# A change to a kernel

A Trainium2 kernel in Tile. Each change is traced through the code before it is run; then its result is given, and at the end why.

## The inputs

From the reference program:

~~~python
D_MODEL = 1024
BATCH = 1
SEQ = 2048
DEPTH = 1
PLE_DIM = 256
MLA_HEADS = 4
QK_NOPE_DIM = 128
QK_ROPE_DIM = 64
QK_HEAD_DIM = QK_NOPE_DIM + QK_ROPE_DIM
V_HEAD_DIM = 128
Q_LORA_RANK = 256
KV_LORA_RANK = 128
ROPE_THETA = 10000.0
MLA_WIDTH = MLA_HEADS * V_HEAD_DIM
Q_BLOCK = 128
MLSTM_HEADS = 4
MLSTM_HEAD_DIM = 128
MLSTM_WIDTH = MLSTM_HEADS * MLSTM_HEAD_DIM
CONV_WIDTH = 4
CHUNK = 64
D_MIX = MLA_WIDTH + MLSTM_WIDTH
IN_SIZES = (Q_LORA_RANK, KV_LORA_RANK, QK_ROPE_DIM, MLSTM_WIDTH, MLSTM_WIDTH, MLSTM_WIDTH, MLSTM_WIDTH, MLSTM_HEADS, MLSTM_HEADS)
D_IN = sum(IN_SIZES)
D_FF = ((8 * D_MODEL + 3 * 256 - 1) // (3 * 256)) * 256
EPS = 1e-6
kernel_name = "hymba_mla_mlstm_layer"
_drawn_inputs = setup_inputs
def setup_inputs(seed: int = 0) -> dict:
    key = jax.random.key(seed)
    ks = jax.random.split(key, 26)
    f32 = jnp.float32
    def nrm(k, shape, scale):
        return jax.random.normal(k, shape, f32) * scale
    def gain(k, shape):
        return 1.0 + 0.05 * jax.random.normal(k, shape, f32)
    L = DEPTH
    x = nrm(ks[0], (BATCH, SEQ, D_MODEL), 1.0)
    p = nrm(ks[1], (DEPTH, BATCH, SEQ, PLE_DIM), 1.0)
    offset = jax.random.randint(ks[2], (BATCH, 1), 0, 1024, dtype=jnp.int32)
    positions = (offset + jnp.arange(SEQ, dtype=jnp.int32)[None, :]).astype(jnp.int32)
    return {
        "x": x,
        "p": p,
        "positions": positions,
        "attn_pre_norm": gain(ks[3], (L, D_MODEL)),
        "attn_post_norm": gain(ks[4], (L, D_MODEL)),
        "w_in": nrm(ks[5], (L, D_MODEL, D_IN), D_MODEL ** -0.5),
        "q_norm": gain(ks[6], (L, Q_LORA_RANK)),
        "kv_norm": gain(ks[7], (L, KV_LORA_RANK)),
        "w_uq": nrm(ks[8], (L, Q_LORA_RANK, MLA_HEADS * QK_HEAD_DIM), Q_LORA_RANK ** -0.5),
        "w_ukv": nrm(ks[9], (L, KV_LORA_RANK, MLA_HEADS * (QK_NOPE_DIM + V_HEAD_DIM)), KV_LORA_RANK ** -0.5),
        "conv_w": nrm(ks[10], (L, CONV_WIDTH, 2 * MLSTM_WIDTH), CONV_WIDTH ** -0.5),
        "conv_b": nrm(ks[11], (L, 2 * MLSTM_WIDTH), 0.02),
        "gate_bias_i": nrm(ks[12], (L, MLSTM_HEADS), 0.1),
        "gate_bias_f": 3.0 + nrm(ks[13], (L, MLSTM_HEADS), 0.5),
        "mlstm_norm": gain(ks[14], (L, MLSTM_WIDTH)),
        "w_out": nrm(ks[15], (L, D_MIX, D_MODEL), D_MIX ** -0.5),
        "ffn_pre_norm": gain(ks[16], (L, D_MODEL)),
        "ffn_post_norm": gain(ks[17], (L, D_MODEL)),
        "w_gate": nrm(ks[18], (L, D_MODEL, D_FF), D_MODEL ** -0.5),
        "w_up": nrm(ks[19], (L, D_MODEL, D_FF), D_MODEL ** -0.5),
        "w_down": nrm(ks[20], (L, D_FF, D_MODEL), D_FF ** -0.5),
        "w_ple_proj": nrm(ks[21], (L, PLE_DIM, D_MODEL), PLE_DIM ** -0.5),
        "w_ple_gate": nrm(ks[22], (L, D_MODEL, D_MODEL), D_MODEL ** -0.5),
    }
def setup_inputs(seed=0):
    import zlib
    import numpy as np
    out = dict(_drawn_inputs(seed))
    spreads = {}
    factors = {'q_norm': 7.204,
     'kv_norm': 4.168,
     'conv_b': 28.607,
     'gate_bias_i': 200.0,
     'gate_bias_f': 30.832,
     'mlstm_norm': 8.0}
    for name, (base, spread) in spreads.items():
        noise = np.random.default_rng([zlib.crc32(name.encode()), seed]).standard_normal(out[name].shape)
        drawn = base * np.exp(spread * noise) if base else spread * noise
        out[name] = __import__('jax').numpy.asarray(drawn.astype(out[name].dtype))
    for name, factor in factors.items():
        out[name] = (out[name] * factor).astype(out[name].dtype)
    return out
~~~

## The kernel

This version passes the check below. Parts that the changes do not touch are left out, as marked.

~~~python
import functools
import math
from contextlib import ExitStack
import concourse.bass as bass
import concourse.tile as tile
from concourse import mybir
F32 = mybir.dt.float32
F32R = mybir.dt.float32r
I32 = mybir.dt.int32
AF = mybir.ActivationFunctionType
ALU = mybir.AluOpType
AX = mybir.AxisListType
# ... lines 13 to 15 left out
D = 1024
T = 2048
TB = 512
NB = T // TB
KD = D // P
# ... lines 21 to 34 left out
SHARED = dict(acc=6, tt=2, sq=1, ld=5, wr=4, st=2, xh=28, xl=28, wh=7, wl=7)
OWN = dict(raw=4, ct=7, ppl=5, ao=2, mq=2)
# ... lines 37 to 40 left out
def two_pi_parts():
# ... lines 42 to 45 left out
    for _ in range(6):
        e = math.floor(math.log2(float(rest)))
        step = Fraction(2) ** (e - 10)
        part = (rest // step) * step
        parts.append(float(part))
        rest -= part
    return parts
class Layer:
# ... lines 54 to 59 stand in the diff
    def tl(self, name, dt=F32):
        pool = self.shared if name in SHARED else self.g
        return pool.tile([P, TB + 3 if name == "raw" else TB], dt, name=name, bufs=SHARED.get(name) or OWN[name])
    def setup(self):
        nc, a = self.nc, self.a
        c = self.const = self.pool(self.ctx, "const")
        self.ones = c.tile([P, 1], F32, name="ones")
# ... lines 67 to 70 left out
        self.shared = self.pool(self.ctx, "tiles")
# ... lines 72 to 97 left out
        self.q_r = [dt([2, P, TB], F32, name=f"q_r{b}") for b in range(NB)]
        self.k_r = [dt([64, TB], F32, name=f"k_r{b}") for b in range(NB)]
        self.mix = [dt([2 * H, P, TB], F32, name=f"mix{b}") for b in range(NB)]
        self.y1 = [dt([KD, P, TB], F32, name=f"y1_{b}") for b in range(NB)]
        self.h1 = [dt([KD, P, TB], F32, name=f"h1_{b}") for b in range(NB)]
        self.h1op = [dt([7, P, TB], F32, name=f"h1op{k}") for k in range(4)]
        self.hfop = [[dt([7, P, TB], F32, name=f"hfop{i}_{m}") for m in range(KF // 2)] for i in range(2)]
# ... lines 105 to 111 stand in the diff
    def split(self, src, hi, lo, hi_eng="act", lo_eng="dve"):
        if hi_eng == "act":
            self.nc.scalar.copy(out=hi, in_=src)
        else:
            self.nc.vector.tensor_copy(out=hi, in_=src)
        self.tt(lo_eng, lo, src, hi.bitcast(F32), ALU.subtract)
    def mm3(self, out, w, x, start, stop, onto=False):
# ... lines 119 to 122 left out
    def rsqrt(self, pool, name, m, shape, v=None):
# ... lines 124 to 127 left out
        for _ in range(3):
# ... lines 129 to 137 left out
    def rms_begin(self, pool, acc, n, name="nrm"):
        nc = self.nc
        st = self.aux()
        for j in range(4):
            nc.tensor.matmul(st[:, j:j + 1], acc[:, j * P:(j + 1) * P], self.rmean[n], start=True, stop=True)
# ... lines 143 to 145 left out
    def along(self, ps, y):
        for j in range(4):
            self.nc.tensor.transpose(ps[:, j * P:(j + 1) * P], y[:, j:j + 1].broadcast_to([P, P]), self.ident)
    def rms_end(self, y, tag="acc"):
# ... lines 150 to 152 left out
        self.nc.scalar.copy(out=r, in_=rb)
        return r
    def defer(self, f, hooks=1):
        self.later.append([hooks, f])
    def rms_later(self, acc, n, then, hooks=1, lag=0):
        def begin():
            y = self.rms_begin(self.g, acc, n)
            f = lambda: then(self.rms_end(y))
            for _ in range(lag):
                f = lambda f=f: self.soon.append(f)
            self.soon.append(f)
        if hooks == int(hooks):
            self.defer(begin, hooks)
        else:
            self.defer(lambda: self.soon.append(begin), int(hooks))
    def run_later(self):
        due = []
        for x in self.later:
            x[0] -= 1
            if x[0] <= 0:
                due.append(x)
        self.later = [x for x in self.later if x[0] > 0]
        for _, f in due:
            f()
    def run_soon(self):
        todo, self.soon = self.soon, []
        for f in todo:
            f()
    def last(self, engine):
        engine = getattr(mybir.EngineType, engine)
        return next(i for i in reversed(self.nc.cur_bb.bb.instructions) if i.engine == engine)
    def after(self, engine):
        return self.tc.issue_after(self.last(engine))
    def behind(self):
        return self.after("PE")
    @staticmethod
    def spaced(steps, n):
        return [f for x in steps for f in [x] + (n - 1) * [lambda: None]]
    def tick(self):
# ... lines 192 to 197 stand in the diff
        self.marks = self.marks[-SLACK - 1:]
        mark = self.marks[0] if self.marks else None
        return ExitStack() if mark is None else self.tc.issue_after(mark)
    def bank(self):
        return self.ps.tile([P, TB], F32, name="ps")
    def aux(self):
        return self.psx.tile([P, TB], F32, name="psx")
    def square_sum(self, acc, src, first, eng="dve", tag="sq"):
        nc = self.nc
        if first:
            nc.scalar.activation(out=acc, in_=src, func=AF.Square)
            return
        sq = self.tl(tag)
        nc.scalar.activation(out=sq, in_=src, func=AF.Square)
        self.tt(eng, acc, acc, sq, ALU.add)
    def acc_tile(self):
        return self.tl("acc")
    def load(self, src, alt=False, tag=None, n=TB):
        t = self.tl(tag or ("ct" if alt else "ld"))
        self.nc.sync.dma_start(out=t[:, :n], in_=src)
        return t
    def x_pair(self, src, lo_eng="dve"):
        hi = self.tl("xh", F32R)
        lo = self.tl("xl", F32R)
        self.split(src, hi, lo, "act", lo_eng)
        return hi, lo
    def w_pair(self, src, n=TB, lo_eng="dve"):
        hi = self.tl("wh", F32R)
# ... lines 226 to 233 stand in the diff
        st = self.xs = {}
        self.raws = {}
        self.ops = [[] for _ in range(7)]
        for n, k in enumerate(LEAD):
            x = self.raws[k] = get(k, 0, "ct" if n > 5 else "xl" if n % 2 else "xh")
            st[k, 0] = self.x_pair(x, "dve")
            self.ops[0 if k < 4 else 2].append(st[k, 0])
    def lead_second(self, get):
        ops, raws, st, tt = self.ops, self.raws, self.xs, self.tt
        late = {}
        def straight(kk):
            for k in (kk, 4 + kk):
                x = late[k] = get(k, 1, None)
                st[k, 1] = self.x_pair(x, "dve")
            ops[6].append(st[4 + kk, 1])
        def sums(kk):
            b11, b12, b21, b22 = raws[kk], late[kk], raws[4 + kk], late[4 + kk]
# ... lines 251 to 253 left out
            ops[1].append(self.x_pair(t2, "dve"))
            tt("dve", b12, b22, b12, ALU.subtract)
            ops[3].append(self.x_pair(b12, "dve"))
            ops[4].append(self.x_pair(t1))
            tt("dve", b21, b21, t2, ALU.subtract)
            ops[5].append(self.x_pair(b21))
        for n, (f, kk) in enumerate(((straight, 0), (straight, 1), (sums, 0), (straight, 2), (sums, 1), (straight, 3),
                                     (sums, 2), (sums, 3))):
# ... lines 262 to 266 left out
        return ops
    def w_ops(self, w1, w2, first):
        tt = self.tt
        a11, a12 = self.w_load(w1[:, 0:512]), self.w_load(w1[:, 512:1024])
        a21, a22 = self.w_load(w2[:, 0:512]), self.w_load(w2[:, 512:1024])
# ... lines 272 to 275 left out
        o0 = self.w_pair(a11)
        o2 = self.w_pair(a12)
        tt("dve", s2, s1, a11, ALU.subtract)
        def sixth():
            tt("dve", a12, a12, s2, ALU.subtract)
            return self.w_pair(a12)
        if first:
            o6 = sixth()
        o1 = self.w_pair(s2)
        o4 = self.w_pair(s1)
        tt("dve", a21, a11, a21, ALU.subtract)
        o3 = self.w_pair(a21)
        o5 = self.w_pair(a22)
        if not first:
            o6 = sixth()
        return [o0, o1, o2, o3, o4, o5, o6]
    def w_sum(self, w1, w2, n, dst):
        tt = self.tt
        a11, a12, a21, a22 = (self.load(w[:, z * n:(z + 1) * n], n=n)[:, :n] for w in (w1, w2) for z in range(2))
        s1, s2 = (self.tl("tt")[:, :n] for _ in range(2))
        tt("dve", s1, a21, a22, ALU.add)
        tt("dve", s2, s1, a11, ALU.subtract)
        tt("dve", a21, a11, a21, ALU.subtract)
        s4 = self.tl("sq")[:, :n]
        tt("dve", s4, a12, s2, ALU.subtract)
        for i, x in enumerate((a11, s2, a12, a21, s1, a22, s4)):
            self.nc.sync.dma_start(out=dst[i][:, :n], in_=x)
    def fed(self, hi, lo, src, n=TB):
        hi, lo = self.tl(hi, F32R), self.tl(lo, F32R)
        raw = lo.bitcast(F32)[:, :n]
        self.nc.sync.dma_start(out=raw, in_=src)
        self.nc.scalar.copy(out=hi[:, :n], in_=raw)
        self.tt("dve", lo[:, :n], raw, hi[:, :n].bitcast(F32), ALU.subtract)
        return hi, lo
    def w_fed(self, src, n):
        o = {i: self.fed("wh", "wl", src[i][:, :n], n) for i in FED}
        return [o[i] for i in range(7)]
    def x_sums(self, b11, b12, b21, b22, dst, t3, t4):
        tt, dma = self.tt, self.nc.sync.dma_start
# ... lines 315 to 319 left out
        dma(out=dst[4], in_=t1)
        tt("dve", t2, b22, t1, ALU.subtract)
        dma(out=dst[1], in_=t2)
        tt("dve", t3, b22, b12, ALU.subtract)
        dma(out=dst[3], in_=t3)
        tt("dve", t4, b21, t2, ALU.subtract)
        dma(out=dst[5], in_=t4)
# ... lines 327 to 337 stand in the diff
        seq = [(jb, j) for jb in jobs for j in range(1 if jb["lead"] else 0, len(jb["pairs"]))]
        after = dict(zip(map(id, jobs), jobs[1:]))
# ... lines 340 to 346 stand in the diff
                    if self.side:
                        self.side.pop(0)()
                    self.run_soon()
                    self.run_later()
            jb["xo"][i] = [self.fed("xh", "xl", src) for src in jb["feed"](i)]
        def step(m, i, bank, first=True):
            jb, j = seq[m]
            wo, xo, n = state[m]["w"], jb["xo"], jb["n"]
            with ExitStack() if order[0] is None else self.tc.issue_after(order[0]):
                for kk in range(n):
                    with self.paced():
                        s = slice(kk * P, (kk + 1) * P)
                        self.mm3(bank, (wo[i][0][:, s], wo[i][1][:, s]), xo[i][kk], first and kk == 0, kk == n - 1,
                                 not first)
            order[0] = self.last("PE")
            if id(jb) in after and j == len(jb["pairs"]) - 1:
                feed(after[id(jb)], i)
            with self.behind():
                self.tick()
                if i in (1, 3):
                    self.run_soon()
                if i == 4:
                    self.run_later()
        def part(m, i, t, bank):
            jb, j = seq[m]
            if not jb["sums"]:
                c = self.tl("ct")
                nc.scalar.copy(out=c, in_=bank)
                state[m][i, t] = c
                return
            kind, tiles = jb["sums"]
            if kind == "first" and (j, i, t) not in tiles:
                c = tiles[j, i, t] = self.tl("wr" if j == 0 else "ppl" if j == 1 or (j, i, t) == (3, 1, 0) else "ct")
                nc.scalar.copy(out=c, in_=bank)
# ... lines 381 to 383 left out
        def whole(m, i, t, bank):
            jb, j = seq[m]
            if jb["sums"]:
                part(m, i, t, bank)
                if jb["sums"][0] == "last":
                    jb["emit"](j, i, t, jb["sums"][1].pop((j, i, t)))
                return
            x = state[m].pop((i, t), None)
            c = jb["place"] and jb["place"](j, i, t)
            if c is None:
                c = self.tl("ct") if x is None else x
            if x is None:
                nc.scalar.copy(out=c, in_=bank)
            else:
                tt("dve", c, bank, x, ALU.add)
            out = state[m]["out"]
            out.append((i, t, c))
            if jb["late"]:
                if len(out) == 4:
                    for i, t, c in out:
                        jb["emit"](j, i, t, c)
            else:
# ... lines 406 to 413 stand in the diff
            part(m, 0, 0, s["a"])
        def p2(m):
            bank = self.bank()
            step(m, 2, bank)
            whole(m, 0, 0, bank)
        def p6(m):
            step(m, 1, state[m]["a"], False)
# ... lines 421 to 449 left out
        for m in range(1, final + 1):
# ... lines 451 to 459 left out
            with self.behind():
                self.run_soon()
                self.run_later()
        p5(final)
        whole(final, 1, 1, state[final]["b"])
        p4(final)
        p3(final)
# ... lines 467 to 478 stand in the diff
                s = slice(k % 4 * P, (k % 4 + 1) * P)
                for i in range(2):
                    wh, wl = w[i, k // 4]
                    with self.paced():
                        self.mm3(ps[i], (wh[:, s], wl[:, s]), xs[k, t], n == 0, n == KD - 1)
                with self.behind():
                    if n not in (4, 7):
                        self.tick()
                    if n == 5:
                        self.run_soon()
                    if n == 7:
                        self.run_later()
            for i in (1, 0) if t else (0, 1):
                c = place and place(0, i, t)
                if c is None:
                    c = self.tl("ct")
                nc.scalar.copy(out=c, in_=ps[i])
                emit(0, i, t, c)
    def plain_ops(self, get):
        xs = {}
        for k in range(KD):
            for t in range(2):
                xs[k, t] = self.x_pair(get(k, t))
        return xs
    def plain(self, xs, w, emit):
        nc = self.nc
        for n in range(KD):
            ps = [self.bank() for _ in range(2)]
            for k0 in (0, 4):
                wh, wl = self.w_pair(self.w_load(w(n, k0)), lo_eng="dve")
                for k in range(k0, k0 + 4):
                    s = slice((k - k0) * P, (k - k0 + 1) * P)
                    for t in range(2):
                        self.mm3(ps[t], (wh[:, s], wl[:, s]), xs[k, t], k == 0, k == KD - 1)
                with self.behind():
                    self.run_soon()
                    if k0:
                        self.run_later()
            for t in range(2):
                emit(n, t, ps[t])
    def phase1(self):
        nc, a, V = self.nc, self.a, self.vecs
        st = ExitStack()
        with st:
            self.g = self.pool(st, "inp")
            self.ps = self.pool(st, "ps", bufs=8 - PSX, space=PSUM)
# ... lines 525 to 527 left out
            self.side = list(self.rope_steps())
# ... lines 529 to 531 left out
            x0, rs = self.lead(unit)
            def next_x(k, t, alt=False, tag=None):
                return self.load(a["xT"][k, :, (2 + t) * TB:(3 + t) * TB], alt, tag)
            scale = {}
            def next_stats():
                for t in range(2):
                    acc = self.acc_tile()
                    for k in range(KD):
                        self.square_sum(acc, next_x(k, t), k == 0, "dve")
                        yield
                    self.rms_later(acc, 1024, lambda r, t=t: scale.__setitem__(t, r), lag=3)
            self.lead_second(lambda k, t, tag: unit(x0[k, t], k, rs[t]))
            last = self.last("DVE")
            rest, self.side = self.side, []
            def behind(f):
                with self.tc.issue_after(last):
                    f()
            self.side = [lambda f=f: behind(f) for f in rest] + 21 * [lambda: None] + self.keys_values(0) + self.query_weights()
            halo = self.project(0, self.ops, None, next_stats(), self.xs)
            self.until(lambda: 1 in scale)
            get = lambda k, t, tag: unit(next_x(k, t, k >= 4, tag), k, scale[t])
            self.lead_first(get)
            self.lead_second(get)
            self.project(1, self.ops, halo, None, self.xs)
    def lead(self, unit):
        nc, a, g, V = self.nc, self.a, self.g, self.vecs
        w, n = {}, 4
        def weight(i, o):
            raw = self.w_load(a["w_in"][i][:, o * 512:(o + 1) * 512])
            if (i, o) == (3, 1):
                hi, lo = (self.tl("ct", F32R) for _ in range(2))
                self.split(raw, hi, lo, "act", "dve")
                return hi, lo
            return self.w_pair(raw, lo_eng="dve")
        pair = [(self.tl("xh", F32R), self.tl("xl", F32R)) for _ in range(KD)]
        rs, x0 = {}, {}
        rows = (7, 17, 13, 16, 6), (0, 4, 10, 2, 11, 12), (1, 5, 14, 3, 15)
        for name, at in zip(("ld", "xh", "xl"), rows):
            for i in at:
                x0[i % 10, i // 10] = self.tl(name)
        ps, acc, y = {}, {}, {}
        got = []
        def arrive(t, k):
# ... lines 575 to 577 left out
            got.append(self.last("SP"))
            if k == 0:
                acc[t] = self.tl("ct")
            if k or t:
                self.square_sum(acc[t], x, k == 0, tag="acc")
        def begin(t):
            y[t] = self.rms_begin(g, acc[t], 1024)
        def end(t):
            rs[t] = self.rms_end(y[t])
        def finish(t):
            for i in (2, 3, 0, 1):
                c = self.tl("ct")
                nc.vector.tensor_tensor(c, ps[t][i], rs[t], ALU.mult)
                self.latent(0, i, t, c)
        first = lambda: self.lead_first(lambda k, t, tag: unit(x0[k, t], k, rs[t]))
        todo = {(1, 1): lambda: (end(0), finish(0)), (1, 3): lambda: (begin(1), first()), (1, 5): lambda: end(1)}
        for t in range(2):
            ps[t] = [self.bank() for _ in range(n)]
            if t:
                for k in range(KD):
                    arrive(t, k)
                begin(0)
            for k in range(KD):
# ... lines 601 to 603 left out
                hi, lo = pair[k]
                nc.scalar.activation(out=hi, in_=x, func=AF.Copy, scale=V[:, k:k + 1])
                nc.vector.scalar_tensor_tensor(lo, x, V[:, k:k + 1], hi.bitcast(F32), ALU.mult, ALU.subtract)
                for i in range(n):
                    if t == 0 and k % 4 == 0:
                        w[i, k // 4] = weight(i, k // 4)
                        if (i, k) == (0, 0):
                            self.square_sum(acc[t], x, True)
                    s = slice(k % 4 * P, (k % 4 + 1) * P)
                    wi = w[i, k // 4]
                    self.mm3(ps[t][i], (wi[0][:, s], wi[1][:, s]), (hi, lo), k == 0, k == KD - 1)
                todo.get((t, k), lambda: None)()
                if t == 0 and k > 0 and len(self.side) > 3:
# ... lines 617 to 619 left out
    def latent(self, tb, i, t, c):
# ... lines 621 to 627 left out
        first = (b, kind) not in self.acc_l
        if first:
            self.acc_l[b, kind] = self.acc_tile()
        acc = self.acc_l[b, kind]
        self.square_sum(acc, c, first)
        if i == 2 or not first:
            def begin():
                self.y_l[b, kind] = self.rms_begin(self.g, acc, 128 if i == 2 else 256, "y" + kind)
            self.defer(begin, 1 + t)
    def put(self, ps, dst, tb, shape=None):
        c = self.tl("ld" if tb else "ct")
        self.nc.scalar.copy(out=c, in_=ps)
        self.nc.sync.dma_start(out=dst, in_=c if shape is None else c.rearrange("p (j d) -> p j d", j=shape))
    def keys_values(self, tb):
        nc, V = self.nc, self.vecs
        def normalise(t):
            b = 2 * tb + t
            x = self.load(self.lat_raw[b][2])
# ... lines 646 to 648 left out
            ps = self.aux()
            for j in range(4):
                nc.tensor.transpose(ps[:, j * P:(j + 1) * P], x[:, j * P:(j + 1) * P], self.ident)
            self.put(ps, self.c_t[b], tb)
        return [lambda: normalise(0), lambda: normalise(1)]
    def query_weights(self):
        nc, a = self.nc, self.a
        st = {}
        def fetch(name, i):
            st["raw"] = self.load(a[name][:, i * TB:(i + 1) * TB])
        def keys():
            st["k"] = [self.tl("tt", F32R) for _ in range(2)]
            self.split(st["raw"], *st["k"])
            fetch("w_uqT", 0)
        def heads(i):
            w = [self.tl("acc", F32R) for _ in range(2)]
# ... lines 665 to 667 left out
            ps = self.aux()
            for j in range(4):
                h = 2 * i + j // 2
                s, k = slice(j * P, (j + 1) * P), slice(h * P, (h + 1) * P)
                self.mm3(ps[:, s], (w[0][:, s], w[1][:, s]), (st["k"][0][:, k], st["k"][1][:, k]), True, True)
            self.put(ps, self.w_qk[:, i * TB:(i + 1) * TB], 0)
        return [lambda: fetch("w_ukT", 0), keys, lambda: heads(0), lambda: heads(1)]
    def value_weights(self):
        nc, a = self.nc, self.a
        st = {}
        todo = [(h, i) for h in range(H) for i in range(2)]
        def fetch(n):
            if n < len(todo):
                h, i = todo[n]
                raw = st["raw"] = self.tl("ld")
                src = a["w_out"][4 * i:4 * i + 4][:, :, h * P:(h + 1) * P]
                nc.sync.dma_start(out=raw.rearrange("p (n d) -> p n d", n=4), in_=src.rearrange("n p d -> p n d"))
        def values():
            st["v"] = [self.tl("tt", F32R) for _ in range(2)]
            self.split(st["raw"], *st["v"])
            fetch(0)
        def product(n):
            h, i = todo[n]
            w = self.tl("acc", F32R), self.tl("sq", F32R)
# ... lines 692 to 694 left out
            ps = self.aux()
            self.mm3(ps, (st["v"][0][:, s], st["v"][1][:, s]), w, True, True)
            self.put(ps, self.w_vo[i][:, :, s].rearrange("n p d -> p n d"), 1, 4)
        first = lambda: st.__setitem__("raw", self.load(a["w_uvT"]))
        return [first, values] + [lambda n=n: product(n) for n in range(len(todo))]
    def queries(self, tb):
        nc, a, V = self.nc, self.a, self.vecs
        st = {}
        def normalise(t):
            b = 2 * tb + t
            r = self.rms_end(self.y_l[b, "q"], "sq")
            st["x"] = []
            for i in range(2):
                x = self.load(self.lat_raw[b][i])
                nc.vector.scalar_tensor_tensor(x, x, V[:, 8 + i:9 + i], r, ALU.mult, ALU.mult)
                hi, lo = [self.tl("raw", F32R)[:, :TB] for _ in range(2)]
                self.split(x, hi, lo)
                st["x"].append((hi, lo))
        def fetch(i0):
            src = self.w_qk[:, i0 * 512:(i0 + 1) * 512] if i0 < 2 else a["w_uqr"]
            st["raw"] = self.load(src)
        def weight():
            st["w"] = [self.tl("acc", F32R) for _ in range(2)]
            self.split(st["raw"], *st["w"])
        def product(i):
            w = st["w"]
            ps = self.aux()
# ... lines 722 to 743 left out
        steps = []
# ... lines 745 to 773 left out
    def project(self, tb, xo, halo, stats, lead):
# ... lines 775 to 782 left out
        def place(j, n, t):
# ... lines 784 to 800 left out
        def emit(j, n, t, c):
# ... lines 802 to 834 left out
        self.strassen(xo, [(w[p], w[q]) for p, q in order], emit, lead, place)
# ... lines 836 to 838 left out
    def rope_steps(self):
        nc, a, g = self.nc, self.a, self.g
        v, stt, ts, tt = nc.vector, nc.vector.scalar_tensor_tensor, nc.vector.tensor_scalar, nc.vector.tensor_tensor
# ... lines 842 to 844 left out
        def load():
            ropec = m["ropec"] = g.tile([P, 1], F32, name="ropec")
            nc.scalar.dma_start(out=ropec, in_=a["ropec"])
            r, k, kl, kh = (self.tl("raw")[:, :TB] for _ in range(4))
            pos = k.bitcast(I32)
            for b in range(NB):
                nc.scalar.dma_start(out=pos[32 * b:32 * b + 32, :],
                                    in_=a["positions"][b * TB:(b + 1) * TB].partition_broadcast(32))
            v.tensor_copy(out=r, in_=pos)
            ts(r, r, ropec[:, 0:1], None, ALU.mult)
            m["t"] = r, k, kl, kh
# ... lines 856 to 884 left out
        def last():
# ... lines 886 to 896 left out
        st = ExitStack()
# ... lines 898 to 920 left out
    def gates(self):
# ... lines 922 to 928 left out
        for _ in range(2):
# ... lines 930 to 979 left out
        def turn():
# ... lines 981 to 985 left out
    def mlstm(self):
# ... lines 987 to 998 left out
        def load(b, h):
            half, t = divmod(b, 2)
            at = slice(t * TB, (t + 1) * TB)
            def fetch(name, src):
                x = self.tl(name)
                nc.sync.dma_start(out=x, in_=src)
                return x.rearrange("p (c l) -> p c l", l=P)
            r = slice(h * NC + 4 * b, h * NC + 4 * b + 4)
            mxb = fetch("wr", self.rd[0, r].rearrange("c l -> (c l)").partition_broadcast(P))
            inb = fetch("wr", self.rd[1, r].rearrange("c l -> (c l)").partition_broadcast(P))
            q, k = fetch("mq", self.qk[half][h, :, at]), fetch("st", self.qk[half][4 + h, :, at])
            vt, so = fetch("wl", self.vT[half][h, :, at]), fetch("wl", self.so[half][h, :, at])
            return q, k, vt, so, mxb, inb
        def ahead(n, got):
            b, h = units[n]
            q, k, vt, so, mxb, inb = got
            u = self.cols[:, 0, h * NC + 4 * b:h * NC + 4 * b + 4]
            va = self.vaug[n % 3]
            nc.gpsimd.tensor_tensor(mxb, mxb, self.mask2.unsqueeze(1).broadcast_to([P, 4, P]), ALU.add)
            for z in range(4):
                nc.scalar.activation(out=mxb[:, z], in_=mxb[:, z], func=AF.Exp, scale=-1.0, bias=u[:, z:z + 1])
            nc.gpsimd.tensor_tensor(inb, inb, q, ALU.mult)
            v_ps = bank()
            for z in range(4):
                nc.tensor.transpose(v_ps[:, z * P:(z + 1) * P], vt[:, z], self.ident)
            nc.scalar.copy(out=va[:, :, 0:128], in_=v_ps.rearrange("p (c d) -> p c d", d=P))
            return va
        ready = load(*units[0])
# ... lines 1027 to 1029 left out
        for n, (b, h) in enumerate(units):
            q, k, vt, so, mxb, inb = ready
            if n + 1 < len(units):
                ready = load(*units[n + 1])
# ... lines 1034 to 1050 left out
            hb = tile("tt")
            ss = g.tile([P, 4], F32, name="ss", bufs=2)
            mine = va
            for hh in range(2):
                two = (2 * hh, 2 * hh + 1)
                yield
                if hh == 1:
# ... lines 1058 to 1060 left out
                    if n + 1 < len(units):
                        va = ahead(n + 1, ready)
# ... lines 1063 to 1081 left out
            for z in range(4):
                sq = g.tile([P, P], F32, name="hsq", bufs=1)
                nc.scalar.activation(out=sq, in_=hb[:, z], func=AF.Square, accum_out=ss[:, z:z + 1])
# ... lines 1085 to 1097 left out
    def attention(self):
# ... lines 1099 to 1101 left out
        before = None
        kn, vn = [], []
        for h in range(H):
            for qb in reversed(range(NB)) if h == H - 1 else range(NB):
                if h == 0:
                    kn.append(self.fetch(self.c_n[qb], "xh", "xh"))
                    vn.append(self.fetch(self.c_t[qb], "xh", "xh"))
                if h == 0:
                    raw = self.tl("ld")
                    for z in range(2):
                        nc.sync.dma_start(out=raw[64 * z:64 * z + 64], in_=self.k_r[qb])
                    hi, lo = self.tl("xh", F32R), self.tl("xl", F32R)
                    self.split(raw, hi, lo, "act", "pool")
                    self.kr.append((hi, lo))
# ... lines 1116 to 1118 left out
        for _ in self.memory:
            pass
    def fetch(self, src, hi, lo):
        raw = self.load(src)
        hi, lo = self.tl(hi, F32R), self.tl(lo, F32R)
        self.split(raw, hi, lo, "act", "pool")
        return hi, lo
    def attend(self, h, qb, kn, vn, before):
# ... lines 1127 to 1129 left out
        raw = self.tl("ld")
# ... lines 1131 to 1133 left out
        nc.scalar.copy(out=qr, in_=raw)
# ... lines 1135 to 1141 left out
        for j in range(4):
            qs = slice(j * P, (j + 1) * P)
            scores = []
            for c in range(nch):
# ... lines 1146 to 1159 left out
                scores.append(s_ps[:, :w])
# ... lines 1161 to 1181 left out
        def weigh(part):
            if part == 0:
                o_ps.append(self.psO.tile([P, TB], F32, name="ps_o"))
            for kt in range(part * nch, (part + 1) * nch):
# ... lines 1186 to 1194 left out
                else:
                    th = self.tl("acc", F32R)
                    tl = self.tl("acc", F32R)
                    ph, pl = th[:, c0:], tl[:, c0:]
                    a0, b0 = c0, 0
                nc.scalar.copy(out=ph[:, b0:], in_=t_ps[:, c0:])
# ... lines 1201 to 1204 left out
                while self.credit >= 1.0:
                    self.credit -= 1.0
                    next(self.memory, None)
            if part == 2:
                r_ps = self.psT.tile([P, TB], F32, name="ps_t")
                self.along(r_ps, rs)
                nc.scalar.copy(out=o, in_=r_ps)
# ... lines 1212 to 1215 left out
    def phase3(self):
        nc, a, V = self.nc, self.a, self.vecs
        st = ExitStack()
        with st:
            self.g = self.pool(st, "ffn")
            self.ps = self.pool(st, "ps", bufs=8 - PSX, space=PSUM)
            self.psx = self.pool(st, "psx", bufs=PSX, space=PSUM)
            rf = {}
            self.h1_done, self.h2_done, self.r2 = 0, [0, 0], {}
            def straight(xs, w, tb, dst, accs):
                for t in range(2):
                    accs[2 * tb + t] = self.acc_tile()
                def emit(n, t, ps):
                    b = 2 * tb + t
                    c = self.tl("ct")
                    nc.scalar.copy(out=c, in_=ps)
                    nc.sync.dma_start(out=dst[b][n], in_=c)
                    self.square_sum(accs[b], c, n == 0, "dve")
                self.plain(xs, w, emit)
            acc1, held = {}, {}
            def first_norm(b, r):
                acc = self.acc_tile()
                def step(i):
# ... lines 1239 to 1242 left out
                    y = held[b, n] = self.load(self.y1[b][n], tag=tag)
                    x = self.load(a["xT"][n, :, b * TB:(b + 1) * TB], tag="ppl")
# ... lines 1245 to 1247 left out
                    self.square_sum(acc, y, i == 0, "dve")
                    if i == KD - 1:
                        self.rms_later(acc, 1024, lambda r: ready(b, r), 6 if b < 2 else b + 1)
                steps = [lambda n=n: step(n) for n in range(KD)]
                if b < 2:
                    self.side += self.spaced(steps, 2)
                else:
                    for f in steps:
                        f()
            def scaled(tb):
                def get(k, t, tag):
                    if 2 * tb + t == 2:
                        x = held[2 * tb + t, k]
                    else:
                        x = self.load(self.h1[2 * tb + t][k], k >= 4, tag)
                    nc.vector.scalar_tensor_tensor(x, x, V[:, 24 + k:25 + k], rf[2 * tb + t], ALU.mult, ALU.mult)
                    return x
                return get
            def ready(b, r):
                rf[b] = r
                if 0 in rf and 1 in rf and b < 2:
                    self.side += self.spaced([lambda kk=kk: self.h1_sums(kk, rf) for kk in range(4)], 9)
                    self.side += self.spaced(self.weight_sums(), 9)
                if b >= 2:
                    self.lead_first(scaled(1)) if b == 2 else self.lead_second(scaled(1))
            for tb in (1, 0):
                mixed = lambda k, t: self.load(self.mix[2 * tb + t][k], k % 2)
                w_out = lambda n, k0: a["w_out"][n][:, 512:1024] if k0 else self.w_vo[n // 4][n % 4]
                straight(self.plain_ops(mixed), w_out, tb, self.y1, acc1)
                for b in (2 * tb, 2 * tb + 1):
                    self.rms_later(acc1[b], 1024, lambda r, b=b: first_norm(b, r), 1 if tb else 2)
            self.until(lambda: 3 in rf)
            jobs = [self.gate_up(1, xo=self.ops, lead=self.xs),
                    self.gate_up(0, feed=lambda i: [x[i] for x in self.h1op],
# ... lines 1282 to 1293 stand in the diff
            self.run_later()
    def h1_sums(self, kk, rf):
        nc, V = self.nc, self.vecs
        def get(k, t):
            x = self.load(self.h1[t][k])
            nc.vector.scalar_tensor_tensor(x, x, V[:, 24 + k:25 + k], rf[t], ALU.mult, ALU.mult)
            return x
        b = [get(k, t) for k in (kk, 4 + kk) for t in range(2)]
        self.x_sums(*b, self.h1op[kk], b[1], self.tl("sq"))
        self.h1_done += 1
    def weight_sums(self):
        a = self.a
        steps = []
        for c, (k0, n) in enumerate(CHUNKS):
# ... lines 1308 to 1313 stand in the diff
        return self.a["w_down"][2 * j][:, s], self.a["w_down"][2 * j + 1][:, s]
    def gate_up(self, tb, **how):
        nc, a = self.nc, self.a
        half, got = {}, {}
        def emit(j, n, t, c):
            if n == 0:
                nc.scalar.activation(out=c, in_=c, func=AF.Silu)
            half[j, n, t] = c
            if (j, 1 - n, t) in half:
                s, u = half.pop((j, 0, t)), half.pop((j, 1, t))
                x = got[j, t] = self.tl("ppl" if t else "acc")
# ... lines 1325 to 1327 left out
                if all(i in got for i in quad):
                    b = [got.pop(i) for i in quad]
                    self.x_sums(*b, self.hfop[tb][m], b[1], self.tl("sq"))
        return self.job([(a["w_gate"][j], a["w_up"][j]) for j in range(KF)], emit, **how)
    def down(self, tb):
        nc, tiles, accs, got = self.nc, {}, {}, {0: 0, 1: 0}
        def emit(j, i, t, c):
# ... lines 1335 to 1340 left out
            if got[t] == KD:
                self.rms_later(accs[t], 1024, lambda r: self.second_norm(tb, t, r))
        jobs = []
        for c, (k0, n) in enumerate(CHUNKS):
            pairs = [self.down_pair(j, k0, n) for j in range(KD // 2)]
            jobs.append(self.job(
                pairs, emit, n=n, sums=("last" if c == 2 else "more" if c else "first", tiles),
                weights=lambda j, first, c=c, n=n: self.w_fed(self.w_sums[f"down{c}", j], n * P),
                feed=lambda i, k0=k0, n=n: [x[i] for x in self.hfop[tb][k0 // 2:k0 // 2 + n]]))
        return jobs
    def second_norm(self, tb, t, r):
# ... lines 1352 to 1356 left out
        def half(kk, z):
            for t in range(2):
                k, b = 4 * z + kk, 2 * tb + t
                y, h = self.load(self.y2[b][k]), self.load(self.h1[b][k], tag="acc" if tb else "tt")
# ... lines 1361 to 1364 left out
                    nc.sync.dma_start(out=self.h2[b][k], in_=y)
            if z and tb:
                b = [got[z, t] for z in range(2) for t in range(2)]
                nc.sync.dma_start(out=self.h2op[kk][7], in_=b[1])
                self.x_sums(*b, self.h2op[kk], self.tl("st"), self.tl("st"))
            self.h2_done[tb] += z
        steps = [lambda kk=kk, z=z: half(kk, z) for kk in range(4) for z in range(2)]
# ... lines 1372 to 1413 stand in the diff
                h = self.load(self.h2op[i][7] if tb else self.h2[b][i])
                nc.vector.tensor_tensor(c, c, h, ALU.add)
            else:
                xo = the["xo"]
                hi, lo = xo[0][i] if i < 4 else xo[6 if t else 2][i - 4]
# ... lines 1419 to 1433 stand in the diff
        k.setup()
        for i in range(1, phases + 1):
            getattr(k, f"phase{i}")()
        return k
def layout(inp):
    import numpy as np
# ... lines 1440 to 1446 left out
    a["xT"] = f(n["x"][0].T.reshape(KD, P, T))
    a["pT"] = f(n["p"][0, 0].T.reshape(2, P, T))
# ... lines 1449 to 1465 left out
    at = [k0 + 2 * m + z for k0, c in CHUNKS for z in range(2) for m in range(c)]
    a["w_down"] = f(tiles(n["w_down"][0]).reshape(KD, P, KF, P)[:, :, at].reshape(KD, P, DFF))
    a["w_ple_gate"] = f(tiles(n["w_ple_gate"][0]))
# ... lines 1469 to 1486 left out
def kernel(**inputs):
# ... lines 1488 to 1495 left out
    aps["outT"] = nc.dram_tensor("outT", (KD, P, T), F32, kind="ExternalOutput").ap()
# ... lines 1497 to 1501 left out
~~~

## The check

Each version is built for the chip and then run in the instruction-level simulator with its race detector on. The run must end, and the outputs must be finite and agree with the reference within bounds. A version can fail by a data race, a semaphore race, a deadlock, NaN or inf, wrong values, a read of memory that it has not written, or a refusal by the build. The simulator fills memory that was never written with NaN and refuses most reads of bytes that still belong to an earlier tile. Tile gives a tile its slot at its first write; tiles of one tag take their slots in the order in which the code first writes them, while other ready work may be reordered; a deadlock over slots is found when the kernel is built.

## Change 1, to the kernel above

~~~diff
--- before.py
+++ after.py
@@ -54,6 +54,7 @@
     def __init__(self, ctx, tc, a):
         self.ctx, self.tc, self.nc, self.a = ctx, tc, tc.nc, a
         self.later, self.soon, self.side, self.marks = [], [], [], []
+        self.beside, self.ticks = [], 0
     def pool(self, stack, name, bufs=1, space=None):
         kw = {} if space is None else {"space": space}
         return stack.enter_context(self.tc.tile_pool(name=name, bufs=bufs, reuse_waits="tile", **kw))
@@ -105,7 +106,7 @@
         self.h2op = [dt([8, P, TB], F32, name=f"h2op{k}") for k in range(4)]
         self.h2 = [dt([KD, P, TB], F32, name=f"h2_{b}") for b in range(2)]
         self.w_sums = {(w, j): dt([7, P, TB], F32, name=f"w_sums_{w}_{j}")
-                       for w in ("down0", "down1", "down2") for j in range(KD // 2)}
+                       for w in ("down0", "down1", "down2", "ple") for j in range(KD // 2)}
         self.y2 = [dt([KD, P, TB], F32, name=f"y2_{b}") for b in range(NB)]
     def tt(self, eng, out, x, y, op):
         (self.nc.gpsimd if eng == "pool" else self.nc.vector).tensor_tensor(out=out, in0=x, in1=y, op=op)
@@ -192,6 +193,9 @@
         before = self.last("PE")
         if self.side:
             self.side.pop(0)()
+        self.ticks += 1
+        if self.beside and self.ticks % 2:
+            self.beside.pop(0)()
         mark = self.last("PE")
         self.marks.append(None if mark is before else mark)
     def paced(self):
@@ -226,8 +230,8 @@
         lo = self.tl("wl", F32R)
         self.split(src[:, :n], hi[:, :n], lo[:, :n], "act", lo_eng)
         return hi, lo
-    def w_load(self, src, n=TB):
-        t = self.tl("wr")
+    def w_load(self, src, n=TB, tag="wr"):
+        t = self.tl(tag)
         self.nc.sync.dma_start(out=t[:, :n], in_=src)
         return t
     def lead_first(self, get):
@@ -327,11 +331,11 @@
     def strassen(self, xo, pairs, emit, lead, place=None, late=False):
         self.stream([self.job(pairs, emit, xo=xo, lead=lead, place=place, late=late)])
     def job(self, pairs, emit, xo=None, lead=None, place=None, late=False, n=4, weights=None, feed=None,
-            begin=None, ready=None, sums=None):
+            hooks=None, ready=None, sums=None, stage="wr"):
         if weights is None:
             weights = lambda j, first: self.w_ops(*pairs[j], first)
         return dict(pairs=pairs, emit=emit, xo=xo or [None] * 7, lead=lead, place=place, late=late, n=n,
-                    weights=weights, feed=feed, begin=begin, ready=ready, sums=sums)
+                    weights=weights, feed=feed, hooks=hooks or {}, ready=ready, sums=sums, stage=stage)
     def stream(self, jobs):
         nc, tt = self.nc, self.tt
         order = [None]
@@ -340,7 +344,7 @@
         state = {}
         if jobs[0]["lead"]:
             jb = jobs[0]
-            self.straight_pair(*jb["pairs"][0], jb["lead"], jb["emit"], jb["place"])
+            self.straight_pair(*jb["pairs"][0], jb["lead"], jb["emit"], jb["place"], jb["stage"])
         def feed(jb, i):
             if jb["ready"]:
                 while not jb["ready"]():
@@ -406,8 +410,7 @@
                 jb["emit"](j, i, t, c)
         def p1(m):
             jb, j = seq[m]
-            if j == 0 and jb["begin"]:
-                jb["begin"]()
+            jb["hooks"].get(j, lambda: None)()
             s = state[m] = dict(w=jb["weights"](j, m == 0), out=[])
             s["a"] = self.bank()
             step(m, 0, s["a"])
@@ -467,12 +470,12 @@
         with self.behind():
             self.run_soon()
             self.run_later()
-    def straight_pair(self, w1, w2, xs, emit, place):
+    def straight_pair(self, w1, w2, xs, emit, place, stage):
         nc = self.nc
         w = {}
         for i, src in enumerate((w1, w2)):
             for z in range(2):
-                w[i, z] = self.w_pair(self.w_load(src[:, z * 512:(z + 1) * 512]), lo_eng="dve")
+                w[i, z] = self.w_pair(self.w_load(src[:, z * 512:(z + 1) * 512], tag=stage))
         for t in range(2):
             ps = [self.bank() for _ in range(2)]
             for n, k in enumerate(LEAD):
@@ -1282,12 +1285,21 @@
                                  ready=lambda: self.h1_done == 4)]
             for tb in (1, 0):
                 jobs += self.down(tb)
-            self.stream(jobs + [self.embed(1, feed=lambda i: [x[i] for x in self.h2op], ready=lambda: self.h2_done[1] == 4)])
-            self.until(lambda: self.h2_done[0] == 4)
+            one, begin = self.embed(1, feed=lambda i: [x[i] for x in self.h2op], ready=lambda: self.h2_done[1] == 4)
+            jobs[-1]["hooks"][2] = begin
+            zero, begin = self.embed(0, stage="ld")
+            one["hooks"][3] = begin
+            self.stream(jobs + [one])
+            while self.h2_done[0] < 4:
+                self.run_soon()
+                self.run_later()
+                if self.beside:
+                    self.beside.pop(0)()
             get = lambda k, t, tag: self.load(self.h2[t][k], k >= 4, tag)
             self.lead_first(get)
             self.lead_second(get)
-            self.stream([self.embed(0, xo=self.ops, lead=self.xs)])
+            zero["xo"], zero["lead"] = self.ops, self.xs
+            self.stream([zero])
     def until(self, ready):
         while not ready():
             self.run_soon()
@@ -1308,6 +1320,9 @@
             for j in range(KD // 2):
                 steps.append(lambda c=c, k0=k0, n=n, j=j: self.w_sum(
                     *self.down_pair(j, k0, n), n * P, self.w_sums[f"down{c}", j]))
+        for j in range(KD // 2):
+            steps.append(lambda j=j: self.w_sum(a["w_ple_gate"][2 * j], a["w_ple_gate"][2 * j + 1], TB,
+                                                self.w_sums["ple", j]))
         return steps
     def down_pair(self, j, k0, n):
         s = slice(k0 * P, (k0 + 2 * n) * P)
@@ -1372,42 +1387,38 @@
         if tb:
             self.side += self.spaced(steps, 8)
         else:
-            self.side[0:0] = steps
+            self.beside += steps
     def embed(self, tb, **how):
         nc, a = self.nc, self.a
         done, st, pp = {}, {}, {}
         last = KD // 2 - 1
         def embed_in(t, k):
-            x = self.load(a["pT"][k, :, (2 * tb + t) * TB:(2 * tb + t + 1) * TB])
-            pp[t, k] = hi, lo = self.tl("acc", F32R), self.tl("ppl", F32R)
+            x = self.load(a["pT"][k, :, (2 * tb + t) * TB:(2 * tb + t + 1) * TB], tag="tt")
+            pp[t, k] = hi, lo = self.tl("wr", F32R), self.tl("ppl", F32R)
             self.split(x, hi, lo)
         def weight(j):
             raw = self.load(a["w_ple_proj"][:, j * 512:(j + 1) * 512], tag="tt")
-            st["w"] = [self.tl(x, F32R) for x in ("sq", "ppl")]
+            st["w"] = [self.tl(x, F32R) for x in ("sq", "st")]
             self.split(raw, *st["w"])
-        def project(n, t):
+        def ahead(j, n, t):
             w = st["w"]
             ps = self.aux()
             for k in range(2):
                 s = slice((2 * n + k) * P, (2 * n + k + 1) * P)
                 self.mm3(ps, (w[0][:, s], w[1][:, s]), pp[t, k], k == 0, k == 1)
-            return ps
-        def ahead(n, t):
-            done[n, t] = self.tl("acc" if t else "ld")
-            nc.scalar.copy(out=done[n, t], in_=project(n, t))
+            y = done[j, n, t] = self.tl("acc")
+            nc.scalar.copy(out=y, in_=ps)
         def steps(j):
-            turn = ((0, 0), (1, 0), (1, 1), (0, 1)) if j == 0 else ((0, 0), (1, 1), (1, 0), (0, 1))
-            products = [lambda n=n, t=t: ahead(n, t) for n, t in turn]
-            return [lambda: weight(j)] + (products if j > tb else [])
+            turn = (0, 0), (1, 1), (1, 0), (0, 1)
+            return [lambda: weight(j)] + [lambda n=n, t=t: ahead(j, n, t) for n, t in turn]
         def begin():
             self.side += [lambda t=t, k=k: embed_in(t, k) for t in range(2) for k in range(2)] + steps(0)
         def emit(j, n, t, c):
             i = 2 * j + n
             b = 2 * tb + t
-            if "w" not in st:
-                for _ in range(5):
-                    self.side.pop(0)()
-            y = done.pop((n, t)) if (n, t) in done else project(n, t)
+            while (j, n, t) not in done:
+                self.side.pop(0)()
+            y = done.pop((j, n, t))
             nc.scalar.activation(out=c, in_=c, func=AF.Sigmoid)
             nc.vector.tensor_tensor(c, y, c, ALU.mult)
             if i < 4 and t == 1:
@@ -1419,15 +1430,12 @@
                 nc.vector.tensor_tensor(c, c, hi.bitcast(F32), ALU.add)
                 self.tt("dve", c, c, lo.bitcast(F32), ALU.add)
             nc.sync.dma_start(out=a["outT"][i, :, b * TB:(b + 1) * TB], in_=c)
-            if j < last and (n, t) == (0, 1):
+            if j < last and (n, t) == (0, 0):
                 self.side += steps(j + 1)
         w = a["w_ple_gate"]
-        the = self.job([(w[2 * j], w[2 * j + 1]) for j in range(KD // 2)], emit, late=True, **how)
-        if tb:
-            the["begin"] = begin
-        else:
-            begin()
-        return the
+        pairs = [(w[2 * j], w[2 * j + 1]) for j in range(KD // 2)]
+        the = self.job(pairs, emit, weights=lambda j, first: self.w_fed(self.w_sums["ple", j], TB), **how)
+        return the, begin
 def layer(tc, a, phases=3):
     with ExitStack() as ctx:
         k = Layer(ctx, tc, a)
~~~

### Trace

**1. The diff, hunk by hunk.**
- `__init__`: adds `beside`, `ticks`.
- `w_sums`: four more DRAM tiles `("ple", j)`, `[7, P, TB]`.
- `tick`: after the `side` pop, every odd tick pops one `beside` step.
- `w_load`, `job`, `straight_pair`: a tag parameter, `stage`.
- `job` and `p1`: `begin` becomes `hooks`, a dict keyed by j.
- `phase3`: embed(1)'s `begin` hooks onto j=2 of the last `down(0)` job, embed(0)'s onto j=3 of `one`; `zero["xo"]` and `["lead"]` are filled later.
- `weight_sums`: four more steps.
- `second_norm(0)`: its steps go to `beside`.
- `embed`: tags become tt for raw, wr+ppl for `pp`, sq+st for weights, acc for products; every product is made ahead; `late` is gone; weights come through `w_fed`.

**2. Are the `ple` sums right and written before they are read?** `w_sum` stores `(a11, s2, a12, a21, s1, a22, s4)`. `w_ops` returns o0=a11, o1=s2, o2=a12, o3=a11-a21, o4=s1, o5=a22, o6=a12-s2. The indices agree, because `a21` is overwritten by `a11 - a21` before the store. With n=512, `w[:, z*512:(z+1)*512]` takes the same halves, and `w_fed(..., TB)` reads 512 columns back.

For time, `spaced(self.weight_sums(), 9)` grows from 108 to 144 entries, behind 36 for `h1_sums`, so 180 in all. D_FF is 2816, so there are 22 pairs and about 154 ticks in each gate_up. About 308 ticks run before `down(1)`, and the sums are finished by then. Tile orders the DRAM tile's store before the load.

**3. Do the hooks fire?** `jb["hooks"].get(j, lambda: None)()` runs in `p1`. `seq` starts at j=1 only for a job with a lead; `jobs[-1]` and `one` have none, so j=2 and j=3 are both reached. `zero` has no hook. Its `xo` is `[None] * 7` until `zero["xo"], zero["lead"] = ...`; `emit` reads the same dict through `the["xo"]`, and only once the stream runs.

**4. Can `side.pop(0)` meet an empty list?** `emit` loops `while (j, n, t) not in done`. Steps for j=0 come from `begin`. Steps for j+1 are appended at emit (j,0,0), which `p2(m)` reaches through `whole(m, 0, 0, bank)` and `straight_pair` emits first. No product of a later pair can be asked for earlier. This list is never short.

**5. wr and ppl for embed(1): four of 4, four of 5.** The down sums hold wr for j=0, ppl for j=1 and for (3,1,0), until the last chunk pops them. The hook is at j=2, near tick 70 of the 84 of `down(0)`. `second_norm(1)` put up to 64 entries in `side` earlier, so `embed_in` comes later still, in FIFO order. By then j=0 is emitted, and j=1 as well unless the left-out loop delays its last products. The held (3,1,0) plus four makes five, exactly the ppl count.

For embed(0), four wr slots are asked for again. `steps(3)` of embed(1) was queued at emit (2,0,0), before `p1` of j=3 adds embed(0)'s steps. All readers of the old `pp`, which only `ahead` uses, therefore stand earlier in the code. `stage="ld"` keeps the lead weights of `zero` off the full wr tag; `w_fed` needs none.

**6. Is acc, 6 slots, enough?** In the last pair of `down(0)`, two `accs` and four products make six. The two `rms_end` tiles come after; each `accs` tile is released by `rms_begin`, which stands before `rms_end`.

A middle trip, j to j+1: emit (j,0,0) frees one. With two `r` tiles alive and three products of pair j left, `ahead(j+1,0,0)` fills the sixth, or waits if (j-1,0,1) is still alive. `ahead(j+1,1,1)` may be coded one tick before emit (j,1,1), and its copy then waits. Does that wait close a circle? The emit needs the bank from matmuls already ahead of the waiting copy, the sigmoid, and the multiply that reads the old `y`. None of these reads the new tile. The copy holds an aux bank only for that time. A later mark can cover only the aux matmul, not its copy.

Last trip: `zero`'s products begin as `one`'s last are consumed. In `straight_pair`, two products remain after t=0 and four of j=1 come, six again.

**7. sq, one slot.** `weight` holds sq until its four products are done. Should emits of the last `down(0)` pair square through sq, they may wait for those products. The products need `pp`, aux and the acc slots counted in step 6, none released by those emits. For `zero`, `weight` may run before `lead_second`. Should the left-out lines 251 to 253 take sq, the sums would hold ld tiles that `straight_pair` wants; those lines are not printed, so nothing is rested on them.

**8. st and tt.** `weight`'s low half uses one of 2 st; `second_norm(1)` takes two, but earlier in the `side` order. In the printed lines of this stretch, tt holds only raw tiles and the `h` loads of `second_norm(0)`, all short-lived.

**9. Does `second_norm(0)` finish?** Eight steps, one each second tick, against 28 ticks of embed(1); the rest is drained by `while self.h2_done[0] < 4`, which also runs soon and later. The `h2` loads follow in code, and Tile orders DRAM writes before them.

**10. Legality and `late`.** Without `late`, `whole` calls emit directly on its own `c`. Evacuations of PSUM stay on ScalarE and VectorE, which the Trainium skill's PSUM page permits; GpSimd gets no PSUM operand. The F32R tiles of `embed_in` and `weight` are written by copy or subtraction, in `split`.

**11. Weighing.** No certain fault was found. The riskiest new access is the four wr writes of embed(0)'s `embed_in` over embed(1)'s `pp`; `self.side += steps(j + 1)` at emit (j,0,0) closes it, since all old readers are coded first. The residual risk is a slot deadlock around sq, acc or ppl in the left-out schedule. The forecast is a pass.

Verdict before the run: it passes the check (chance of passing: 74 in 100).

### Result

The version passed the check. It also gave the right result on a Trainium2 chip.

## Why change 1 passed

A near version deadlocked:

~~~text
DeadlockException: Deadlock detected!
Tile wr_25483 (needed by I-25484, InstDMACopy from kernel.py::235) is waiting for a slot of tag 'wr' (without tag= or offset=, a tile's tag is its name) of pool 'tiles' (bufs=4); all of that tag's slots are held by wr_25051, wr_25072, wr_25110, wr_25135.
[cut]
~~~

From that version to this one:

~~~diff
--- before.py
+++ after.py
@@ -231,6 +231,6 @@
         self.split(src[:, :n], hi[:, :n], lo[:, :n], "act", lo_eng)
         return hi, lo
-    def w_load(self, src, n=TB):
-        t = self.tl("wr")
+    def w_load(self, src, n=TB, tag="wr"):
+        t = self.tl(tag)
         self.nc.sync.dma_start(out=t[:, :n], in_=src)
         return t
@@ -332,9 +332,9 @@
         self.stream([self.job(pairs, emit, xo=xo, lead=lead, place=place, late=late)])
     def job(self, pairs, emit, xo=None, lead=None, place=None, late=False, n=4, weights=None, feed=None,
-            hooks=None, ready=None, sums=None):
+            hooks=None, ready=None, sums=None, stage="wr"):
         if weights is None:
             weights = lambda j, first: self.w_ops(*pairs[j], first)
         return dict(pairs=pairs, emit=emit, xo=xo or [None] * 7, lead=lead, place=place, late=late, n=n,
-                    weights=weights, feed=feed, hooks=hooks or {}, ready=ready, sums=sums)
+                    weights=weights, feed=feed, hooks=hooks or {}, ready=ready, sums=sums, stage=stage)
     def stream(self, jobs):
         nc, tt = self.nc, self.tt
@@ -345,5 +345,5 @@
         if jobs[0]["lead"]:
             jb = jobs[0]
-            self.straight_pair(*jb["pairs"][0], jb["lead"], jb["emit"], jb["place"])
+            self.straight_pair(*jb["pairs"][0], jb["lead"], jb["emit"], jb["place"], jb["stage"])
         def feed(jb, i):
             if jb["ready"]:
@@ -471,10 +471,10 @@
             self.run_soon()
             self.run_later()
-    def straight_pair(self, w1, w2, xs, emit, place):
+    def straight_pair(self, w1, w2, xs, emit, place, stage):
         nc = self.nc
         w = {}
         for i, src in enumerate((w1, w2)):
             for z in range(2):
-                w[i, z] = self.w_pair(self.w_load(src[:, z * 512:(z + 1) * 512]), lo_eng="dve")
+                w[i, z] = self.w_pair(self.w_load(src[:, z * 512:(z + 1) * 512], tag=stage))
         for t in range(2):
             ps = [self.bank() for _ in range(2)]
@@ -1288,5 +1288,5 @@
             one, begin = self.embed(1, feed=lambda i: [x[i] for x in self.h2op], ready=lambda: self.h2_done[1] == 4)
             jobs[-1]["hooks"][2] = begin
-            zero, begin = self.embed(0)
+            zero, begin = self.embed(0, stage="ld")
             one["hooks"][3] = begin
             self.stream(jobs + [one])
~~~

The place most likely to break was tag `wr`, four slots. `embed_in` now writes `hi` of all four `pp[t, k]` there, and `begin` of `zero` hooks onto j=3 of `one`, so those four are written while `one` still runs. They stay held until the last `ahead` of `zero`, which `steps(j + 1)` queues only as `zero` emits.

`straight_pair` of `zero` stages four raw weight blocks before its first matmul. Under the default tag each would need a `wr` slot that only later products of the same job release: a circle. `zero, begin = self.embed(0, stage="ld")` with `tag=stage` sends them to `ld`, and the later pairs of `zero` come through `w_fed`, which takes `wh` and `wl` only.

The near version lacks exactly that. Its message has a `wr` tile, needed by an `InstDMACopy`, waiting while four `wr` tiles hold all slots. It places the waiter at `kernel.py::235`, which by the first hunk's header is the `dma_start` of `w_load`; the differing lines move only the call of it in `straight_pair`, so the waiter stands there. The message names no holder by role, but in the printed lines no wr tiles other than the four `pp` highs are held that late. The rule that a slot is reused only after its tile's last access is Tile's; the message shows only that all four slots were held.

The trace in hindsight. The deciding step is 5: "`stage="ld"` keeps the lead weights of `zero` off the full wr tag". Step 11 named a lesser place, the wr writes over embed(1)'s `pp`.

Step 8, "tt holds only raw tiles and the `h` loads of `second_norm(0)`", agrees with the printed code for the stretch it treats, not for the whole kernel: `w_sum` takes two tt through `self.tl("tt")`, and `query_weights` and `value_weights` hold tt pairs, but those come earlier.

The recounts of 36, 144 and 180 entries, 22 pairs and 28 ticks hold. Step 5's delay and step 7's sq doubt rested on left-out lines, step 6 on an assumed order; the pass settles that none deadlocks in this build.

To carry over. When a change parks long-lived tiles in a tag, list every other user of that tag until their last reader, a later job's staging loads included, and check that none must get a slot before that reader can run.
